# A change to a kernel

A Trainium2 kernel in Tile. Each change is traced through the code before it is run; then its result is given, and at the end why.

## The inputs

From the reference program:

~~~python
D_MODEL = 2048
BATCH = 1
SEQ = 256
DEPTH = 1
MLA_HEADS = 8
QK_NOPE = 128
QK_ROPE = 64
V_HEAD = 128
Q_LORA = 512
KV_LORA = 512
ROPE_THETA = 10000.0
Q_BLOCK = 128
GDN_HEADS = 8
GDN_DK = 128
GDN_DV = 128
CONV_WIDTH = 4
CHUNK = 64
GDN_QK = GDN_HEADS * GDN_DK
GDN_V = GDN_HEADS * GDN_DV
CONV_CH = 2 * GDN_QK + GDN_V
D_FF = ((8 * D_MODEL // 3 + 255) // 256) * 256
EPS = 1e-6
IN_SIZES = (Q_LORA, KV_LORA, QK_ROPE, GDN_QK, GDN_QK, GDN_V, GDN_V, GDN_HEADS, GDN_HEADS, 2 * D_MODEL)
IN_WIDTH = Q_LORA + KV_LORA + QK_ROPE + 2 * GDN_QK + 2 * GDN_V + 2 * GDN_HEADS + 2 * D_MODEL
N_MIXERS = 3
EXPAND = 2
D_INNER = EXPAND * D_MODEL
CHUNK_2 = 128
A_GROUPS = 8
A_GROUP_DIM = D_INNER // A_GROUPS
B_GROUPS = 8
B_GROUP_DIM = D_INNER // B_GROUPS
POOL_WINDOWS = (2, 4, 8, 16)
C_GROUPS = len(POOL_WINDOWS)
C_GROUP_DIM = D_INNER // C_GROUPS
_drawn_inputs = setup_inputs
def setup_inputs(seed=0):
    out = dict(first_inputs(seed))
    for name, value in second_inputs(seed + 1).items():
        if name != "x":
            out[name + "_2"] = value
    return out
def setup_inputs(seed=0):
    import zlib
    import numpy as np
    out = dict(_drawn_inputs(seed))
    spreads = {}
    factors = {'b_ada': 5.264,
     'norm_mix': 8.0,
     'norm_ffn': 8.0,
     'q_a_norm': 8.0,
     'kv_a_norm': 8.0,
     'gdn_norm': 8.0,
     'a_v_gain_2': 6.228}
    for name, (base, spread) in spreads.items():
        noise = np.random.default_rng([zlib.crc32(name.encode()), seed]).standard_normal(out[name].shape)
        drawn = base * np.exp(spread * noise) if base else spread * noise
        out[name] = jnp.asarray(drawn.astype(out[name].dtype))
    for name, factor in factors.items():
        out[name] = (out[name] * factor).astype(out[name].dtype)
    return out
~~~

## The kernel

This version passes the check below. Parts that the changes do not touch are left out, as marked.

~~~python
import math
from collections import deque
from contextlib import ExitStack
import numpy as np
import concourse.bass as bass
import concourse.tile as tile
from concourse import mybir
from concourse._compat import with_exitstack
F32 = mybir.dt.float32
F32R = mybir.dt.float32r
I32 = mybir.dt.int32
AF = mybir.ActivationFunctionType
ALU = mybir.AluOpType
AX = mybir.AxisListType
PSUM = bass.MemoryType.PSUM
P = 128
T = 256
NT = T // P
D = 2048
KD = D // P
DFF = 5632
DIN = 4096
H = 8
EPS = 1e-6
NB = 512
NW = 64
NW2 = 5
BACKLOG = 2.5
C_C, C_NMIX, C_NFFN, C_QN, C_KVN, C_CONV, C_BS = 0, 16, 32, 48, 52, 56, 152
N_COLS = 160
K_ID, K_ONES, K_U, K_STRICT, K_AMASK, K_LEV, K_ROPE = 0, 128, 256, 384, 512, 896, 896 + 2 * 128
N_CONST = K_ROPE + 128
# ... lines 33 to 53 left out
def two_pi_parts():
    rest, parts = 2.0 * math.pi, []
    for _ in range(3):
        e = math.floor(math.log2(rest)) - 11
        part = math.floor(rest / 2.0 ** e) * 2.0 ** e
        parts.append(part)
        rest -= part
    return parts
class Pace:
    PER = {"PE": 0.0, "ACT": 0.00083, "DVE": 0.00105}
    def __init__(self):
        self.t = {"PE": 0.0, "ACT": 0.0, "DVE": 0.0, "POOL": 0.0, "SP": 0.0, "DMA": 0.0}
        self.written, self.read, self.alias = {}, {}, {}
        self.end = 0.0
    def key(self, ap):
        n = ap.tensor.name
        return self.alias.get(n, n)
    def op(self, eng, cost, reads, writes, after=0.0):
        start = self.t[eng]
        r, w = [self.key(a) for a in reads], [self.key(a) for a in writes]
        for k in r + w:
            end, by = self.written.get(k, (0.0, eng))
            if by != eng:
                start = max(start, end)
        for k in w:
            for by, end in self.read.get(k, {}).items():
                if by != eng:
                    start = max(start, end)
        end = start + cost
        self.t[eng] = end
        end += after
        for k in r:
            self.read.setdefault(k, {})[eng] = end
        for k in w:
            self.written[k] = end, eng
            self.read[k] = {}
        self.end = max(self.end, end)
        return end
class Paced:
    def __init__(self, engine, name, pace):
        self.engine, self.name, self.pace = engine, name, pace
    def __getattr__(self, what):
        fn = getattr(self.engine, what)
        def call(*args, **kw):
            aps = [a for a in list(args) + list(kw.values()) if hasattr(a, "tensor")]
            out = kw.get("out", aps[0])
            writes = [out] + ([kw["accum_out"]] if kw.get("accum_out") is not None else [])
            reads = [a for a in aps if all(a is not w for w in writes)]
            n = 1
            for d in out.shape[1:]:
                n *= d
            if what == "dma_start":
                nbytes = n * out.shape[0] * 4
                start = self.pace.t[self.name]
                self.pace.t["DMA"] = max(self.pace.t["DMA"], start)
                self.pace.op("DMA", max(nbytes / 360e3, 0.06), reads, writes, 2.0)
            elif self.name == "PE":
                if what == "transpose":
                    cost = 0.12
                elif aps[1].dtype == F32R:
                    cost = 0.0035 + n / 2400.0
                else:
                    cost = max(0.11, 0.03 + 4 * n / 2400.0)
                self.pace.op("PE", cost, reads, writes, 0.1)
            elif self.name == "POOL":
                self.pace.op("POOL", 0.5, reads, writes)
            elif self.name == "ACT":
                cost = 0.16 + 0.00066 * n + (0.1 if kw.get("accum_out") is not None else 0.0)
                self.pace.op("ACT", cost, reads, writes, 0.1)
            else:
                if what == "tensor_reduce":
                    n = 1
                    for d in kw["in_"].shape[1:]:
                        n *= d
                cost = 0.06 + 0.00105 * n
                if any(hasattr(kw.get(s), "tensor") for s in ("scalar", "scalar1", "scalar2")):
                    cost += 0.06
                elif what in ("tensor_scalar", "tensor_copy") and n > 64:
                    cost = 0.06 + 0.00053 * n
                self.pace.op("DVE", cost, reads, writes, 0.1)
            return fn(*args, **kw)
        return call
@with_exitstack
def block_kernel(ctx, tc, A):
    nc = tc.nc
    pace = Pace()
    pe, act, dve = Paced(nc.tensor, "PE", pace), Paced(nc.scalar, "ACT", pace), Paced(nc.vector, "DVE", pace)
    pool, sync = Paced(nc.gpsimd, "POOL", pace), Paced(nc.sync, "SP", pace)
    ctx.enter_context(tc.manual_schedule())
    cp = ctx.enter_context(tc.tile_pool(name="cp", bufs=1))
    sp = ctx.enter_context(tc.tile_pool(name="sp", bufs=1))
    wk = ctx.enter_context(tc.tile_pool(name="wk", bufs=1))
    first_phase = ExitStack()
    p1 = first_phase.enter_context(tc.tile_pool(name="p1", bufs=1))
    ps_g = ctx.enter_context(tc.tile_pool(name="ps_g", bufs=4, space=PSUM))
    ps_m = ctx.enter_context(tc.tile_pool(name="ps_m", bufs=4, space=PSUM))
    dr = ctx.enter_context(tc.tile_pool(name="dr", bufs=1, space=bass.MemoryType.DRAM))
    count = [0]
    second = []
    def name(s):
        count[0] += 1
        return f"{s}_{count[0]}"
    def wt(shape=(P, NB), dt=F32, s="w"):
        return wk.tile(list(shape), dt, tag="w", bufs=NW, name=name(s))
    def wt2(shape=(P, NB), dt=F32, s="w"):
        return second[0].tile(list(shape), dt, tag="w2", bufs=NW2, name=name(s))
    def small(n, s="s"):
        return cp.tile([P, n], F32, tag=f"small{n}", bufs=3 if n >= 64 else 10, name=name(s))
    def keep(shape, s, dt=F32):
        return cp.tile(list(shape), dt, tag=s, bufs=1, name=s)
    def bc(ap, n):
        return ap.unsqueeze(len(ap.shape)).broadcast_to(list(ap.shape) + [n])
    def mid(ap, n):
        return ap.unsqueeze(1).broadcast_to([ap.shape[0], n, ap.shape[1]])
    now = [0.0]
    banks_free = [0.0] * 4
    def mbank(shape=(P, NB)):
        assert banks_free
        banks_free.remove(min(banks_free))
        return ps_m.tile(list(shape), F32, tag="m", name=name("m"))
    def full(n=1):
        return sum(b <= now[0] for b in banks_free) < n
    def done(n=1):
        for _ in range(n):
            banks_free.append(pace.end)
    cols = keep([P, N_COLS], "cols")
    act.dma_start(out=cols, in_=A["cols"])
    con = keep([P, N_CONST], "con")
    act.dma_start(out=con, in_=A["const"])
    ident = con[:, K_ID:K_ID + P]
    ones = con[:, K_ONES:K_ONES + P]
    umask = con[:, K_U:K_U + P]
    strict = con[:, K_STRICT:K_STRICT + P]
    def rsqrt(m, n, s="rs", iters=3):
        t = cp.tile([P, n], I32, tag=f"rsi{n}", bufs=3, name=name("rsi"))
        y = small(n, s)
        a = small(n, "rsa")
        dve.tensor_scalar(out=t, in0=m.bitcast(I32), scalar1=1, scalar2=None, op0=ALU.logical_shift_right)
        dve.tensor_scalar(out=y.bitcast(I32), in0=t, scalar1=-1, scalar2=0x5F3759DF, op0=ALU.mult, op1=ALU.add)
        for _ in range(iters):
            dve.scalar_tensor_tensor(out=a, in0=y, scalar=-0.5, in1=y, op0=ALU.mult, op1=ALU.mult)
            dve.tensor_tensor(out=a, in0=a, in1=m, op=ALU.mult)
            dve.scalar_tensor_tensor(out=y, in0=a, scalar=1.5, in1=y, op0=ALU.add, op1=ALU.mult)
        return y
    def tanh_half(x, out):
        act.activation(out=out, in_=x, func=AF.Tanh, scale=0.5)
    def copy(out, x):
        act.activation(out=out, in_=x, func=AF.Copy)
    def split(src, s, alloc=None):
        alloc = alloc or wt
        h, l = alloc((P, 4, P), F32R, s + "h"), alloc((P, 4, P), F32R, s + "l")
        copy(h, src)
        dve.tensor_tensor(out=l, in0=src, in1=h.bitcast(F32), op=ALU.subtract)
        return h, l
    def tpose4(nat, n=4):
        b = mbank((P, 4, P))
        for k in range(n):
            pe.transpose(b[:, k, :], nat[:, k * P:(k + 1) * P] if len(nat.shape) == 2 else nat[:, k, :], ident)
        return b
    stream = deque()
    loaded = deque()
    ready = deque()
    RAW, AHEAD = 6, 4
    rings = {}
    def ring(x, s, n):
        rings[s] = rings.get(s, -1) + 1
        pace.alias[x.tensor.name] = f"{s}{rings[s] % n}"
    def load():
        while stream and len(loaded) < RAW:
            src, width, fn = stream.popleft()
            if src is None:
                loaded.append((None, fn))
                continue
            raw = sp.tile([P, 2, width], F32, tag="raw", bufs=RAW, name=name("raw"))
            ring(raw, "raw", RAW)
            sync.dma_start(out=raw, in_=src)
            loaded.append((raw, fn))
    def process():
        load()
        while loaded:
            raw, fn = loaded.popleft()
            if fn is not None:
                pace.end = 0.0
                fn(raw)
                load()
                continue
            h = sp.tile(list(raw.shape), F32R, tag="wh", bufs=AHEAD, name=name("wh"))
            l = sp.tile(list(raw.shape), F32R, tag="wl", bufs=AHEAD, name=name("wl"))
            ring(h, "wh", AHEAD)
            ring(l, "wl", AHEAD)
            copy(h, raw)
            dve.tensor_tensor(out=l, in0=raw, in1=h.bitcast(F32), op=ALU.subtract)
            ready.append((h, l))
            load()
            return
    late = []
    active = []
    ready_at = {}
    def spawn(g, first=False):
        ready_at[id(g)] = pace.end
        active.insert(0 if first else len(active), g)
    def spawn_first(g):
        spawn(g, True)
    def chains(force=False):
        if force:
            events = list(ready_at.values()) + banks_free + [pace.t["DVE"] - BACKLOG]
            events = [e for e in events if e > now[0]]
            now[0] = max(pace.t["PE"], min(events) if events else now[0])
        else:
            now[0] = pace.t["PE"]
        ran = True
        while ran:
            ran = False
            for g in list(active):
                if ready_at.get(id(g), 0.0) > now[0] or pace.t["DVE"] > now[0] + BACKLOG:
                    continue
                pace.end = 0.0
                r = next(g, "done")
                if r == "done":
                    active.remove(g)
                    del ready_at[id(g)]
                elif r != "wait":
                    ready_at[id(g)] = pace.end
                    ran = True
    def tick(mm):
        while len(ready) < AHEAD and (stream or loaded):
            process()
        now_, late[:] = late[:], []
        h, l = ready.popleft()
        mm(h, l, 0)
        for f in now_:
            pace.end = 0.0
            f()
        chains()
        mm(h, l, 1)
        chains()
    def idle():
        now_, late[:] = late[:], []
        for f in now_:
            pace.end = 0.0
            f()
        chains(True)
    def until(cond):
        n = 0
        while not cond():
            idle()
            n += 1
            assert n < 4000
    def settle():
        until(lambda: not late and not active)
    def gemm(units, stat, then, width=NB, u0=0):
        banks = [ps_g.tile([P, width], F32, tag="g", name=name("g")) for _ in range(NT)]
        for b in banks:
            ring(b, "g", 4)
        for u in range(units):
            for i in range(0, 4, 2):
                until(lambda: stat[u0 + u] is not None and None not in stat[u0 + u])
                def mm(h, l, k):
                    for t in range(NT):
                        xh, xl = stat[u0 + u][t]
                        first, last = u == 0 and i + k == 0, u == units - 1 and i + k == 3
                        pe.matmul(banks[t], xh[:, i + k, :], h[:, k, :], start=first, stop=False)
                        pe.matmul(banks[t], xh[:, i + k, :], l[:, k, :], start=False, stop=False)
                        pe.matmul(banks[t], xl[:, i + k, :], h[:, k, :], start=False, stop=last)
                tick(mm)
        late.append(lambda: then(banks))
    def to_stat(dst, t, nat, s, alloc=None):
        while full():
            yield "wait"
        b = tpose4(nat)
        yield 0.0
        dst[t] = split(b, s, alloc)
        done()
        yield 0.6
    w_m = A["w_in_m"]
    NFIRST = 12
    def first_src(b, u):
        return (A["w_in_s"] if b == "s" else w_m[b])[u]
    def weights(src):
        return [(src[u, i], src.shape[4], None) for u in range(src.shape[0]) for i in range(2)]
    acc = {}
    def ada_tile(n, late_):
        return wt((P, n), s="acc") if late_ else p1.tile([P, n], F32, tag="acc", bufs=2, name=name("acc"))
    def ada_start(a, row):
        pool.memset(a, 0.0)
        sync.dma_start(out=a[0:1], in_=row)
    def ada_add(a, raw, k):
        dve.scalar_tensor_tensor(out=a, in0=raw, scalar=cact[:, k:k + 1], in1=a, op0=ALU.mult, op1=ALU.add)
    def ada_first(u):
        def begin(_):
            a = ada_tile(2 * NB, False)
            acc["first", u] = a.rearrange("p (i n) -> p i n", i=2)
            ada_start(acc["first", u], A["b_ada"][0:2, u * NB:(u + 1) * NB].unsqueeze(0))
        def step(k):
            def fn(raw):
                ada_add(acc["first", u].rearrange("p i n -> p (i n)"), raw.rearrange("p i n -> p (i n)"), k)
            return fn
        def end(_):
            spawn(first_h(u))
        return ([(None, 0, begin)] + [(A["w_ada1"][u, k], NB, step(k)) for k in range(KD)]
                + ([(None, 0, end)] if u else []))
    def ada(chunk, late_, after):
        n = NB if late_ else 2 * NB
        def begin(_):
            while chunk in (4, 2) and {4: 3, 2: 4}[chunk] not in rows:
                chains(True)
            a = [ada_tile(n, late_) for _ in range(D // n)]
            acc[chunk, "t"] = a
            for j in range(D // n):
                ada_start(a[j], A["b_ada"][chunk:chunk + 1, j * n:(j + 1) * n])
            acc[chunk] = [a[j * NB // n][:, j * NB % n:j * NB % n + NB] for j in range(4)]
        def step(j, k):
            def fn(raw):
                if late_:
                    for i in range(2):
                        ada_add(acc[chunk][2 * j + i], raw[:, i, :], k)
                else:
                    ada_add(acc[chunk, "t"][j], raw.rearrange("p a b -> p (a b)"), k)
            return fn
        return ([(None, 0, begin)]
                + [(A["w_ada"][chunk - 2, j, k].rearrange("p (a b) -> p a b", a=2), NB, step(j, k))
                   for j in range(2) for k in range(KD)]
                + [(None, 0, lambda _: spawn_first(after(chunk)))])
    rows = {}
    def mod_rows(scale):
        def go(chunk):
            out = []
            for j in range(4):
                while full():
                    yield "wait"
                b = mbank()
                pe.matmul(b, ones, acc[chunk][j], start=True, stop=True)
                yield 0.0
                r = wt(s="modrow")
                act.activation(out=r, in_=b, func=AF.Copy, scale=scale)
                done()
                out.append(r)
                yield 0.0
            rows[chunk] = out
        return go
    def mod_cols(chunk):
        while full():
            yield "wait"
        b = mbank((P, KD))
        for k in range(KD):
            pe.matmul(b[:, k:k + 1], acc[chunk][k // 4][:, (k % 4) * P:(k % 4 + 1) * P], ones[:, 0:1],
                      start=True, stop=True)
        yield 0.0
        o = keep([P, KD], f"mod{chunk}")
        dve.tensor_copy(o, b)
        done()
        yield 0.1
        rows[chunk] = o
    def merge(main, side, upto):
        out, n = [], 0
        for i, e in enumerate(main):
            out.append(e)
            m = min(len(side), -(-(i + 1) * len(side) // upto))
            out += side[n:m]
            n = m
        return out + side[n:]
    first_blocks = ["s"] + list(range(NFIRST))
    FIRST_ORDER = ["s", 0, 1, 2, 3, 4, ("q", 0), 5, ("q", 1), 6, ("kv", 0), 7, ("kv", 2), 8, 9, 10, 11]
    SECOND_ORDER = [12, 13, ("q", 2), ("kv", 1), ("kv", 3), 14, 15, 16, 17]
    stream.extend(ada_first(0))
    for u in range(3):
        m = [e for b in first_blocks for e in weights(first_src(b, slice(u, u + 1)))]
        stream.extend(merge(m, ada_first(u + 1), 2 * NFIRST - 5))
    m = []
    for b in FIRST_ORDER:
        if isinstance(b, tuple):
            m += weights(A["w_u" + b[0]][b[1]])
        else:
            m += weights(first_src(b, slice(3, 4)))
    for b in SECOND_ORDER:
        m += weights(A["w_u" + b[0]][b[1]] if isinstance(b, tuple) else w_m[b])
    for j in range(4):
        m += weights(A["w_o_mla"][j])
    m += [e for j in range(4) for e in weights(A["w_o_gdn"][j])]
    m_o = [e for j in range(4) for e in weights(A["w_o"][j])]
    stream.extend(merge(m, ada(3, False, mod_cols) + ada(4, False, mod_cols) + ada(2, False, mod_rows(0.5)),
                        len(m) - 4))
    stream.extend(m_o)
    stream.extend(merge([e for j in range(2 * DFF // NB) for e in weights(A["w_gate_up"][j])],
                        ada(5, True, mod_rows(1.0)), 160))
    for j in range(4):
        stream.extend(weights(A["w_down"][j]))
    for j in range(24):
        stream.extend(weights(A["a_w_in"][j]))
    for j in range(4):
        stream.extend(weights(A["a_w_out"][j]))
    cact = keep([P, KD], "cact")
    tanh_half(cols[:, C_C:C_C + KD], cact)
    dve.tensor_scalar(out=cact, in0=cact, scalar1=0.5, scalar2=0.5, op0=ALU.mult, op1=ALU.add)
    dve.tensor_tensor(out=cact, in0=cact, in1=cols[:, C_C:C_C + KD], op=ALU.mult)
    xT = []
    for u in range(4):
        row = []
        for t in range(NT):
            x_ = wt((P, 4, P), s="xT")
            act.dma_start(out=x_, in_=A["xT"][:, u, t])
            row.append(x_)
        xT.append(row)
    pos = keep([P, NT], "pos", I32)
    act.dma_start(out=pos, in_=A["positions"])
    gnorm = keep([P, P], "gnorm")
    act.dma_start(out=gnorm, in_=A["gdn_norm"].broadcast_to([P, P]))
    headv = keep([P, 16], "headv")
    act.dma_start(out=headv, in_=A["headv"].broadcast_to([P, 16]))
    ssb = mbank((P, NT, P))
    for t in range(NT):
        for u in range(4):
            sq = wt((P, 4, P), s="sq")
            act.activation(out=sq, in_=xT[u][t], func=AF.Square)
            for k in range(4):
                pe.matmul(ssb[:, t, :], ones, sq[:, k, :], start=u == 0 and k == 0, stop=u == 3 and k == 3)
    def side(n):
        while n > 0:
            load()
            raw, fn = loaded.popleft()
            fn(raw)
            n -= raw is not None
    side(9)
    ms = wt((P, NT, P), s="ms")
    dve.tensor_scalar(out=ms, in0=ssb, scalar1=1.0 / D, scalar2=EPS, op0=ALU.mult, op1=ALU.add)
    done()
# ... lines 480 to 486 left out
    def scale_x(u):
        for t in range(NT):
            dve.tensor_tensor(out=xT[u][t], in0=xT[u][t], in1=mid(rsb[:, t, :], 4), op=ALU.mult)
    hT = [None] * 4
    def first_h(u):
        while full():
            yield "wait"
        b = mbank((P, 2, 4))
        for i in range(2):
            for k in range(4):
                pe.matmul(b[:, i, k:k + 1], acc["first", u][:, i, k * P:(k + 1) * P], ones[:, 0:1],
                          start=True, stop=True)
        yield 0.0
# ... lines 500 to 504 left out
        row = []
# ... lines 506 to 516 left out
    for _ in first_h(0):
# ... lines 518 to 520 left out
    def rope_tables():
        posf = small(NT, "posf")
        dve.tensor_copy(posf, pos)
        for t in range(NT):
# ... lines 525 to 544 left out
            dve.scalar_tensor_tensor(out=r, in0=con[:, K_ROPE + 64:K_ROPE + 128], scalar=2.0 * math.pi, in1=r,
                                     op0=ALU.mult, op1=ALU.add)
            dve.tensor_scalar(out=r, in0=r, scalar1=math.pi, scalar2=-math.pi, op0=ALU.min, op1=ALU.max)
            yield 1.0
        act.activation(out=rope, in_=rope, func=AF.Sin)
        yield 0.0
    def rotate(out, x, t, heads):
        sin = mid(rope[:, t, 0:32], heads)
        cos = mid(rope[:, t, 32:64], heads)
        x1, x2 = x[:, :, 0:32], x[:, :, 32:64]
        for o, a, b, op in ((out[:, :, 0:32], x1, x2, ALU.subtract), (out[:, :, 32:64], x2, x1, ALU.add)):
            tmp = wt((P, heads, 32), s="rt")
            dve.tensor_tensor(out=o, in0=a, in1=cos, op=ALU.mult)
            dve.tensor_tensor(out=tmp, in0=b, in1=sin, op=ALU.mult)
            dve.tensor_tensor(out=o, in0=o, in1=tmp, op=op)
            yield 1.0 if heads > 1 else 0.3
    part = {}
    zero = wt(s="zero")
    pool.memset(zero, 0.0)
    dblk = {}
    for g in range(4):
        for n in "mt":
            dblk[g, n] = dr.tile([P, 4 * P], F32, name=f"dblk{n}{g}")
            act.dma_start(out=dblk[g, n], in_=zero)
    def partial(b, u):
        width = 80 if b == "s" else NB
        def then(banks):
            for t in range(NT):
                if u == 0:
                    part[b, t] = wt((P, width), s="part")
                    copy(part[b, t], banks[t])
                else:
                    dve.tensor_tensor(out=part[b, t], in0=part[b, t], in1=banks[t], op=ALU.add)
        gemm(1, hT, then, width=width, u0=u)
    def last_quarter(b, then):
        def go(banks):
            for t in range(NT):
                dve.tensor_tensor(out=part[b, t], in0=part[b, t], in1=banks[t], op=ALU.add)
            then([part[b, t] for t in range(NT)])
        gemm(1, hT, go, width=80 if b == "s" else NB, u0=3)
    spawn(rope_tables())
    for u in range(3):
# ... lines 587 to 592 left out
    def k_pe():
        for t in range(NT):
            kp = wt((P, 2, 64), s="kp")
            yield from rotate(kp[:, 0:1, :], smallp[:, t, 0:64].unsqueeze(1), t, 1)
            dve.tensor_copy(kp[:, 1, :], kp[:, 0, :])
            yield 0.1
            while full():
                yield "wait"
            b = mbank((P, P))
            pe.transpose(b, kp.rearrange("p a b -> p (a b)"), ident)
            yield 0.0
            k_ = keep([P, P], f"kpT{t}")
# ... lines 605 to 614 left out
    def delta_gates():
# ... lines 616 to 626 left out
        act.activation(out=ab, in_=ab, func=AF.Exp)
        act.activation(out=ab, in_=ab, func=AF.Ln, bias=1.0)
        yield 0.2
        dve.scalar_tensor_tensor(out=a_, in0=a_, scalar=0.0, in1=ab, op0=ALU.max, op1=ALU.add)
        dve.scalar_tensor_tensor(out=gl, in0=a_, scalar=-1.0, in1=mid(ea, NT), op0=ALU.mult, op1=ALU.mult)
        dve.tensor_scalar(out=gnorm, in0=gnorm, scalar1=0.5, scalar2=None, op0=ALU.mult)
        yield 0.4
        while full():
            yield "wait"
        b = mbank((P, NT * H))
        pe.matmul(b, umask, gl.rearrange("p t h -> p (t h)"), start=True, stop=True)
        yield 0.0
# ... lines 639 to 643 left out
    def small_done(nat):
        for t in range(NT):
            dve.tensor_copy(smallp[:, t, :], nat[t])
        spawn(delta_gates())
        spawn(k_pe())
# ... lines 649 to 659 left out
        row = []
# ... lines 661 to 703 left out
    def spill(tiles, s):
        d = dr.tile([len(tiles), P, NB], F32, name=f"spill_{s}")
        for i, x in enumerate(tiles):
            sync.dma_start(out=d[i], in_=x)
        def back():
            out = [wt(s=s) for _ in tiles]
            for i, x in enumerate(out):
                sync.dma_start(out=x, in_=d[i])
            return out
        return back
# ... lines 714 to 717 left out
    def v_part(nat, half):
        cv = []
        if callable(nat):
            while len(quarters) < 1:
                yield "wait"
            nat = nat()
            yield 0.0
        yield from conv_block(nat, 16 + 4 * half, cv)
        for g in (2 * half, 2 * half + 1):
            while full() or not gates_done:
                yield "wait"
            b = mbank((P, NT, 2, P))
            for n in range(NT):
                for i in range(2):
                    pe.transpose(b[:, n, i, :], cv[g % 2][:, i, n * P:(n + 1) * P], ident)
            yield 0.0
            o = wt((P, NT, 2, P), s="vb")
# ... lines 735 to 742 left out
    def blocks16(ap):
        return [bass.AP(tensor=ap.tensor, offset=ap.offset + s * P, ap=[[16 * 4 * P + 16, 8], [4 * P, 16], [1, 16]])
                for s in range(4)]
    def solve16(half):
        bl, tm, tt = inv[half][:3]
        for i in range(1, 16):
            dve.tensor_tensor(out=tt[:, 0:i, 0:i], in0=tm[:, 0:i, 0:i].rearrange("p j c -> p c j"),
                              in1=bl[:, i, 0:i].unsqueeze(1).broadcast_to([64, i, i]), op=ALU.mult)
            dve.tensor_reduce(out=tm[:, i, 0:i], in_=tt[:, 0:i, 0:i], axis=AX.X, op=ALU.add, negate=True)
            if i % 4 == 3:
                yield 1.8
        dve.tensor_copy(tt, tm.rearrange("p a b -> p b a"))
        yield 0.2
        inv[half].append("solved")
    small_cache = {}
    quarters = []
    FLIGHT = 2
    def bc_small(tile3, hs):
        key = (id(tile3), hs.start)
        if key not in small_cache:
            s = cp.tile([P, NT, 2], F32, tag="scol", bufs=14, name=name("scol"))
            dve.tensor_copy(s, tile3[:, :, hs])
            small_cache[key] = s
        return bc(small_cache[key].rearrange("p a b -> p (a b)"), P)
    def flat(x):
        return x.rearrange("p a b c -> p (a b) c")
    def gdn(nat, g):
        S4 = (P, NT, 2, P)
        F4 = (P, 4, P)
        hs = slice(2 * g, 2 * g + 2)
        half, q = g // 2, g % 2
        while g - len(quarters) >= FLIGHT:
            yield "wait"
        if callable(nat):
            nat = nat()
            yield 0.0
        conv = conv_block(nat, 4 * g, cv := [])
        while not gates_done:
            yield "wait"
        yield next(conv)
        gu = wt(S4, s="gu")
        dve.tensor_tensor(out=flat(gu), in0=mid(umask, 4), in1=bc_small(gl, hs), op=ALU.mult)
        yield 0.6
        yield from conv
        qT, kT = cv
        while full():
            yield "wait"
        grow = mbank(F4)
        pe.matmul(grow.rearrange("p a c -> p (a c)"), ones, gu.rearrange("p a b c -> p (a b c)"),
                  start=True, stop=True)
        yield 0.0
# ... lines 794 to 799 left out
        while full():
            yield "wait"
        b = mbank(S4)
        for n in range(NT):
            for i in range(2):
                pe.transpose(b[:, n, i, :], kT[:, i, n * P:(n + 1) * P], ident)
        en = wt(F4, s="en")
        dve.tensor_scalar(out=en, in0=d, scalar1=0.0, scalar2=None, op0=ALU.max)
        dve.tensor_scalar(out=d, in0=d, scalar1=0.0, scalar2=None, op0=ALU.min)
        yield 0.6
# ... lines 810 to 833 left out
        b = tpose4(kn)
        bq = mbank((P, 4))
        for n in range(NT):
            for i in range(2):
                pe.matmul(bq[:, 2 * n + i:2 * n + i + 1], sq2[:, i, n * P:(n + 1) * P], ones[:, 0:1],
                          start=True, stop=True)
        kd = wt(F4, s="kd")
# ... lines 841 to 852 left out
        rq = cp.tile([P, 4], F32, tag="rq", bufs=4, name=name("rq"))
        dve.tensor_copy(rq, rsqrt(ss, 4, "rq"))
        yield 1.5
        while full():
            yield "wait"
        kk = mbank(F4)
        for s in range(4):
            pe.matmul(kk[:, s, :], knT[:, s, :], knT[:, s, :], start=True, stop=True)
        dve.tensor_tensor(out=d, in0=d, in1=mid(umask, 4), op=ALU.mult)
        yield 0.6
        L = wt(F4, s="L")
# ... lines 864 to 866 left out
        ld = dr.tile([P, 4 * P], F32, name=f"ld{g}")
        sync.dma_start(out=ld, in_=L.rearrange("p a b -> p (a b)"))
        while full():
            yield "wait"
        kq = mbank(F4)
        for n in range(NT):
            for i in range(2):
# ... lines 874 to 876 left out
        at = wt(F4, s="at")
        dve.tensor_tensor(out=at, in0=kq, in1=d, op=ALU.mult)
        done()
        if q == 0:
            inv[half] = [p1.tile([64, 16, 16], F32, tag=f"inv{i}", bufs=1, name=name("inv")) for i in range(3)]
            tm = inv[half][1]
            pool.memset(tm, 0.0)
            pool.memset(tm.rearrange("p a b -> p (a b)")[:, ::17], 1.0)
        while half not in inv:
            yield "wait"
        bl, tm, tt = inv[half][:3]
        yield 0.6
        for s, src in enumerate(blocks16(ld)):
            sync.dma_start(out=bl[32 * q + 8 * s:32 * q + 8 * s + 8], in_=src)
        inv[half].append("in")
        def masked(lev):
            o = wt(F4, s="Lb")
            dve.tensor_tensor(out=o, in0=L, in1=mid(con[:, K_LEV + lev * P:K_LEV + (lev + 1) * P], 4), op=ALU.mult)
            return o
        Lb = masked(0)
        yield 0.6
        if q == 1:
            while inv[half].count("in") < 2:
                yield "wait"
            yield from solve16(half)
        else:
            while "solved" not in inv[half]:
                yield "wait"
        Dm = wt(F4, s="Dm")
        Dt = wt(F4, s="Dt")
        for src, dst, n in ((tt, Dm, "m"), (tm, Dt, "t")):
            for s, o in enumerate(blocks16(dblk[g, n])):
                sync.dma_start(out=o, in_=src[32 * q + 8 * s:32 * q + 8 * s + 8])
        yield 0.0
        yield 0.0
        for src, dst, n in ((tt, Dm, "m"), (tm, Dt, "t")):
            sync.dma_start(out=dst.rearrange("p a b -> p (a b)"), in_=dblk[g, n])
        yield 0.0
        yield 0.0
        for lev in range(2):
            while full():
                yield "wait"
            X = mbank(F4)
# ... lines 920 to 930 left out
            Y = mbank(F4)
            for s in range(4):
                pe.matmul(Y[:, s, :], Dt[:, s, :], Xs[:, s, :], start=True, stop=True)
            Z = mbank(F4)
# ... lines 935 to 944 left out
        X = mbank((P, 4, hh))
# ... lines 946 to 954 left out
        Y = mbank((P, 4, hh))
# ... lines 956 to 960 left out
        yield 0.0
        while g not in vb or full(2):
            yield "wait"
        v_ = flat(vb[g])
        u = mbank((P, 2, P))
        for i in range(2):
            pe.matmul(u[:, i, :], Dm[:, i, :], v_[:, i, :], start=True, stop=True)
        w_ = mbank((P, 2, P))
        for i in range(2):
            pe.matmul(w_[:, i, :], kbg[:, i, :], Dm[:, 2 + i, :], start=True, stop=True)
# ... lines 971 to 979 left out
        S = mbank((P, 2, P))
# ... lines 981 to 988 left out
        while full():
            yield "wait"
        u = mbank((P, 2, P))
        for i in range(2):
            pe.matmul(u[:, i, :], Dm[:, 2 + i, :], v_[:, 2 + i, :], start=True, stop=False)
            pe.matmul(u[:, i, :], wT[:, i, :], S1[:, i, :], start=False, stop=True)
        yield 0.0
        copy(v1, u)
        done()
        yield 0.0
        while full():
            yield "wait"
        o = mbank(F4)
        for i in range(2):
            pe.matmul(o[:, i, :], at[:, i, :], u0[:, i, :], start=True, stop=True)
        for i in range(2):
            pe.matmul(o[:, 2 + i, :], qg[:, i, :], S1[:, i, :], start=True, stop=False)
            pe.matmul(o[:, 2 + i, :], at[:, 2 + i, :], v1[:, i, :], start=False, stop=True)
        yield 0.0
        sq = wt(F4, s="osq")
# ... lines 1009 to 1019 left out
        on = wt(F4, s="on")
        for s in range(4):
            act.activation(out=on[:, s, :], in_=o[:, s, :], func=AF.Copy, scale=r[:, s:s + 1])
        done()
        while half not in zz:
            yield "wait"
        z_ = zz[half]()
        yield 0.0
        yield 0.0
        for t in range(NT):
            if (half, t) not in ynat:
                ynat[half, t] = wt(F4, s="ynat")
            dve.tensor_tensor(out=ynat[half, t][:, 2 * q:2 * q + 2, :], in0=on[:, 2 * t:2 * t + 2, :],
# ... lines 1033 to 1036 left out
        if ynat[half, "n"] == 2:
            for t in range(NT):
                yield from to_stat(ybT[half], t, ynat[half, t], "yb")
    yaT = [[None] * NT for _ in range(2)]
    qpT = [None] * NT
    scale = float(192 ** -0.5)
    amask = con[:, K_AMASK:K_AMASK + 3 * P]
    def mla_natural(banks, r, s):
        out = []
        for t in range(NT):
            nat = wt(s=s)
            act.activation(out=nat, in_=banks[t], func=AF.Copy, scale=r[:, t:t + 1])
            out.append(nat)
        return out
    def transposed(nat, s, out):
        for t in range(NT):
            while full():
                yield "wait"
            b = tpose4(nat[t])
            yield 0.0
            o = wt((P, 4, P), s=s)
            copy(o, b)
            done()
            out.append(o)
            yield 0.0
    def q_pe(nat):
        for t in range(NT):
            r = wt(s="qpr")
            yield from rotate(r.rearrange("p (h d) -> p h d", h=H), nat[t].rearrange("p (h d) -> p h d", h=H), t, H)
            o = []
            while full():
# ... lines 1068 to 1076 left out
    def attention(hb):
        hi = [wt((P, 4, P), F32R, "yah") for _ in range(NT)]
        lo = [wt((P, 4, P), F32R, "yal") for _ in range(NT)]
        for i in range(4):
            h = 4 * hb + i
            r0 = 64 * (h % 2)
            while (full() or None in qpT or None in kpT or len(heads["q", hb]) < 2 or len(heads["k", hb]) < 2
                   or ("v", hb) not in heads):
                yield "wait"
            qn, kn, v = heads["q", hb], heads["k", hb], heads["v", hb]
            s = mbank((P, 3 * P))
            for j, (t, tk) in enumerate(((0, 0), (1, 0), (1, 1))):
                pe.matmul(s[:, j * P:(j + 1) * P], qn[t][:, i, :], kn[tk][:, i, :], start=True, stop=False)
                pe.matmul(s[:, j * P:(j + 1) * P], qpT[t][r0:r0 + 64, h // 2, :], kpT[tk][r0:r0 + 64, :],
                          start=False, stop=True)
            yield 0.0
            p = wt((P, 3 * P), s="p")
            dve.tensor_tensor(out=p, in0=s, in1=amask, op=ALU.add)
            done()
            mx = small(2, "mx")
            dve.tensor_reduce(out=mx[:, 0:1], in_=p[:, 0:P], axis=AX.X, op=ALU.max)
            dve.tensor_reduce(out=mx[:, 1:2], in_=p[:, P:3 * P], axis=AX.X, op=ALU.max)
            dve.tensor_scalar(out=mx, in0=mx, scalar1=-scale, scalar2=None, op0=ALU.mult)
            yield 1.2
            sm = small(2, "sm")
            for j, c in ((0, slice(0, P)), (1, slice(P, 3 * P))):
                act.activation(out=p[:, c], in_=p[:, c], func=AF.Exp, bias=mx[:, j:j + 1], scale=scale,
                               accum_out=sm[:, j:j + 1])
            yield 0.0
            dve.reciprocal(sm, sm)
            for j, c in ((0, slice(0, P)), (1, slice(P, 3 * P))):
                act.activation(out=p[:, c], in_=p[:, c], func=AF.Copy, scale=sm[:, j:j + 1])
            yield 0.1
# ... lines 1110 to 1117 left out
            while full():
                yield "wait"
            o = mbank((P, 2, P))
            pe.matmul(o[:, 0, :], v[0][:, i * P:(i + 1) * P], pT[:, 0, :], start=True, stop=True)
            pe.matmul(o[:, 1, :], v[0][:, i * P:(i + 1) * P], pT[:, 1, :], start=True, stop=False)
            pe.matmul(o[:, 1, :], v[1][:, i * P:(i + 1) * P], pT[:, 2, :], start=False, stop=True)
            yield 0.0
            for t in range(NT):
# ... lines 1126 to 1134 left out
    def z_block(half):
        def then(nat):
            def go():
                tiles = []
                for t in range(NT):
                    th = wt((P, 4, P), s="zth")
                    tanh_half(nat[t], th.rearrange("p a b -> p (a b)"))
                    yield 0.0
                    o = wt((P, 4, P), s="zz")
                    dve.scalar_tensor_tensor(out=o.rearrange("p a b -> p (a b)"),
                                             in0=th.rearrange("p a b -> p (a b)"),
                                             scalar=1.0, in1=nat[t], op0=ALU.add, op1=ALU.mult)
                    dve.tensor_tensor(out=o, in0=o, in1=mid(gnorm, 4), op=ALU.mult)
                    tiles.append(o.rearrange("p a b -> p (a b)"))
                    yield 1.2
                zz[half] = spill(tiles, f"z{half}")
                yield 0.0
            spawn(go())
        return then
    def gate_a(j):
        def then(nat):
            for t in range(NT):
                tanh_half(nat[t], nat[t])
                ma[j, t] = nat[t]
        return then
    def q_block(hb):
        def then(banks):
            heads["q", hb] = []
            spawn(transposed(mla_natural(banks, lora_r["cq"], "qn"), "qnT", heads["q", hb]))
        return then
    def k_block(hb):
        def then(banks):
            heads["k", hb] = []
            spawn(transposed(mla_natural(banks, lora_r["ck"], "kn"), "knT", heads["k", hb]))
        return then
    def v_block(hb):
        def then(banks):
            heads["v", hb] = mla_natural(banks, lora_r["ck"], "va")
            spawn(attention(hb))
        return then
    thens = {
        "s": small_done,
        0: lambda nat: spawn_first(lora(nat, C_QN, "cq", cqT)),
        1: lambda nat: spawn_first(lora(nat, C_KVN, "ck", ckT)),
        2: lambda nat: spawn(v_part(nat, 0)),
        3: lambda nat: spawn(gdn(nat, 0)),
# ... lines 1181 to 1191 left out
    def up_block(b):
        x, s = (cqT, "cq") if b[0] == "q" else (ckT, "ck")
        until(lambda: s in lora_r)
        gemm(1, x, thens[b])
    for b in FIRST_ORDER:
        if isinstance(b, tuple):
            up_block(b)
        else:
            last_quarter(b, thens[b])
    def gate_b(into, j):
        def then(banks):
            for t in range(NT):
                into[j, t] = wt(s="gate")
                tanh_half(banks[t], into[j, t])
        return then
    for b in SECOND_ORDER:
        if isinstance(b, tuple):
            up_block(b)
        else:
            gemm(4, hT, gate_b(ma, b - 10) if b < 14 else gate_b(gb, b - 14))
    def out_a(j):
        def then(banks):
            for t in range(NT):
                dve.scalar_tensor_tensor(out=ma[j, t], in0=ma[j, t], scalar=1.0, in1=banks[t],
                                         op0=ALU.add, op1=ALU.mult)
        return then
# ... lines 1218 to 1220 left out
    def out_b(j):
        def then(banks):
            for t in range(NT):
                dve.scalar_tensor_tensor(out=gb[j, t], in0=gb[j, t], scalar=1.0, in1=banks[t],
                                         op0=ALU.add, op1=ALU.mult)
                dve.tensor_tensor(out=gb[j, t], in0=gb[j, t], in1=ma[j, t], op=ALU.add)
                spawn_first(to_stat(mixT[j], t, gb[j, t], "mix"))
        return then
    for j in range(4):
        gemm(2, ybT, out_b(j))
    x1d = dr.tile([4, NT, P, NB], F32, name="x1d")
    ssn = keep([P, NT, 4], "ssn")
    x1T = [[None] * NT for _ in range(4)]
    until(lambda: 2 in rows)
    def x1_block(j, xin):
        def then(banks):
            for t in range(NT):
                tmp = wt(s="gm")
                dve.tensor_tensor(out=tmp, in0=banks[t], in1=rows[2][j], op=ALU.mult)
                dve.tensor_tensor(out=xin[t], in0=xin[t], in1=tmp, op=ALU.add)
                act.activation(out=tmp, in_=xin[t], func=AF.Square, accum_out=ssn[:, t, j:j + 1])
                spawn_first(go(t))
        def go(t):
            while full():
                yield "wait"
            b = tpose4(xin[t])
            sync.dma_start(out=x1d[j, t], in_=xin[t])
            yield 0.0
            o = wt((P, 4, P), s="x1T")
            copy(o, b)
            done()
            x1T[j][t] = o
            yield 0.0
# ... lines 1254 to 1264 left out
    def rms_cols(ss3, n=D):
        tot = small(NT, "tot")
        dve.tensor_reduce(out=tot, in_=ss3, axis=AX.X, op=ALU.add)
        dve.tensor_scalar(out=tot, in0=tot, scalar1=1.0 / n, scalar2=EPS, op0=ALU.mult, op1=ALU.add)
        return tot
# ... lines 1270 to 1280 left out
        row = []
# ... lines 1282 to 1291 left out
    second.append(ctx.enter_context(tc.tile_pool(name="wk2", bufs=1)))
    NF = DFF // NB
    aT = [[None] * NT for _ in range(NF)]
    sg = {}
    def gate_ff(j):
        def then(banks):
            for t in range(NT):
                sg[j, t] = wt(s="sg")
                act.activation(out=sg[j, t], in_=banks[t], func=AF.Silu)
        return then
    def up_ff(j):
        def then(banks):
            for t in range(NT):
                dve.tensor_tensor(out=sg[j, t], in0=sg[j, t], in1=banks[t], op=ALU.mult)
                spawn(to_stat(aT[j], t, sg[j, t], "aT", wt2 if 2 * j + t < 2 else wt))
        return then
# ... lines 1308 to 1312 left out
    yd = dr.tile([4, NT, P, NB], F32, name="yd")
    gT = [[None] * NT for _ in range(4)]
    def x2_block(j, x1, fn, an):
        def then(banks):
            for t in range(NT):
                tmp = wt(s="gd")
                dve.tensor_tensor(out=tmp, in0=banks[t], in1=rows[5][j], op=ALU.mult)
                dve.tensor_tensor(out=tmp, in0=tmp, in1=x1[t], op=ALU.add)
                spawn(go(t, tmp))
        def go(t, tmp):
            y = wt(s="y3")
            dve.tensor_tensor(out=y, in0=tmp, in1=fn, op=ALU.mult)
            ya_ = wt(s="y3a")
            dve.tensor_tensor(out=ya_, in0=y, in1=an, op=ALU.mult)
            yield 1.2
            act.activation(out=tmp, in_=tmp, func=AF.Square, accum_out=ssx[:, t, j:j + 1])
            act.activation(out=x1[t], in_=y, func=AF.Square, accum_out=ssy[:, t, j:j + 1])
            sync.dma_start(out=yd[j, t], in_=y)
            yield from to_stat(gT[j], t, ya_, "gT")
# ... lines 1332 to 1337 left out
        fn, an = wt(s="fn"), wt(s="an")
# ... lines 1339 to 1348 left out
    def norms():
        dve.tensor_copy(r3, rsqrt(rms_cols(ssx), NT, "rx"))
        m3 = small(NT, "m3")
        dve.tensor_reduce(out=m3, in_=ssy, axis=AX.X, op=ALU.add)
        dve.tensor_tensor(out=m3, in0=m3, in1=r3, op=ALU.mult)
        dve.tensor_tensor(out=m3, in0=m3, in1=r3, op=ALU.mult)
        dve.tensor_scalar(out=m3, in0=m3, scalar1=1.0 / D, scalar2=EPS, op0=ALU.mult, op1=ALU.add)
        dve.tensor_tensor(out=rg, in0=rsqrt(m3, NT, "rh"), in1=r3, op=ALU.mult)
    ssv = keep([P, NT, 8], "ssv")
    vn = {}
    def v_gm(g):
        def then(banks):
            if g == 0:
                norms()
            for t in range(NT):
                vn[g, t] = wt(s="vn")
                act.activation(out=vn[g, t], in_=banks[t], func=AF.Gelu_apprx_tanh, scale=rg[:, t:t + 1])
            for t in range(NT):
                sq = wt(s="vsq")
                act.activation(out=sq, in_=vn[g, t], func=AF.Square, accum_out=ssv[:, t, g:g + 1])
        return then
# ... lines 1370 to 1392 left out
    def u_gm(g):
        def then(banks):
            us = []
            for t in range(NT):
                us.append(wt(s="u"))
                act.activation(out=us[t], in_=banks[t], func=AF.Gelu_apprx_tanh, scale=rg[:, t:t + 1])
            def go():
                for t in range(NT):
                    while (g, t) not in sv:
                        yield "wait"
                    dve.scalar_tensor_tensor(out=sv[g, t], in0=sv[g, t], scalar=cols[:, C_BS + g:C_BS + g + 1],
                                             in1=us[t], op0=ALU.add, op1=ALU.mult)
                    yield 0.6
            spawn(go())
        return then
    def gate_gm(g):
        def then(banks):
            ss = []
            for t in range(NT):
                ss.append(wt(s="sg"))
                act.activation(out=ss[t], in_=banks[t], func=AF.Silu, scale=rg[:, t:t + 1])
            def go(t):
                dve.tensor_tensor(out=sv[g, t], in0=sv[g, t], in1=ss[t], op=ALU.mult)
                yield 0.6
                yield from to_stat(yT[g], t, sv[g, t], "yT")
            for t in range(NT):
                spawn(go(t))
# ... lines 1420 to 1428 left out
    xo = {}
    def o_block(j, yr, fn):
        def then(banks):
            for t in range(NT):
                o = yr[t]
                dve.scalar_tensor_tensor(out=o, in0=o, scalar=r3[:, t:t + 1], in1=banks[t], op0=ALU.mult, op1=ALU.add)
                sq = wt(s="osq")
                act.activation(out=sq, in_=o, func=AF.Square, accum_out=sso[:, t, j:j + 1])
                xo[j, t] = wt(s="xo")
                dve.tensor_tensor(out=xo[j, t], in0=o, in1=fn, op=ALU.mult)
        return then
    for j in range(4):
        fn = wt(s="fn2")
# ... lines 1442 to 1455 left out
def prepare(inputs):
    f = {k: np.asarray(v) for k, v in inputs.items()}
    def units(w, nb=NB):
        k, n = w.shape
        return w.reshape(k // (4 * P), 2, 2, P, n // nb, nb).transpose(4, 0, 1, 3, 2, 5)
    def col(v):
        return v.reshape(-1, P).T
# ... lines 1463 to 1508 left out
def kernel(**inputs):
# ... lines 1510 to 1513 left out
    for n, a in prepare(inputs).items():
        a = np.ascontiguousarray(a)
        arrays[f"in_{n}"] = a
        aps[n] = nc.dram_tensor(f"in_{n}", a.shape, mybir.dt.from_np(a.dtype), kind="ExternalInput").ap()
    aps["out"] = nc.dram_tensor("out_0", (NT, P, D), F32, kind="ExternalOutput").ap()
# ... lines 1519 to 1523 left out
~~~

## The check

Each version is built for the chip and then run in the instruction-level simulator with its race detector on. The run must end, and the outputs must be finite and agree with the reference within bounds. A version can fail by a data race, a semaphore race, a deadlock, NaN or inf, wrong values, a read of memory that it has not written, or a refusal by the build. The simulator fills memory that was never written with NaN and refuses most reads of bytes that still belong to an earlier tile. Tile gives a tile its slot at its first write; tiles of one tag take their slots in the order in which the code first writes them, while other ready work may be reordered; a deadlock over slots is found when the kernel is built.

## Change 1, to the kernel above

~~~diff
--- before.py
+++ after.py
@@ -113,7 +113,7 @@
                 elif aps[1].dtype == F32R:
                     cost = 0.0035 + n / 2400.0
                 else:
-                    cost = max(0.11, 0.03 + 4 * n / 2400.0)
+                    cost = max(0.11, 0.03 + 4 * n / 2400.0) / (4 if out.shape[0] == 1 else 1)
                 self.pace.op("PE", cost, reads, writes, 0.1)
             elif self.name == "POOL":
                 self.pace.op("POOL", 0.5, reads, writes)
@@ -214,12 +214,13 @@
     loaded = deque()
     ready = deque()
     RAW, AHEAD = 6, 4
+    held = [0]
     rings = {}
     def ring(x, s, n):
         rings[s] = rings.get(s, -1) + 1
         pace.alias[x.tensor.name] = f"{s}{rings[s] % n}"
     def load():
-        while stream and len(loaded) < RAW:
+        while stream and len(loaded) + held[0] < RAW:
             src, width, fn = stream.popleft()
             if src is None:
                 loaded.append((None, fn))
@@ -361,12 +362,12 @@
             acc[chunk, "t"] = a
             for j in range(D // n):
                 ada_start(a[j], A["b_ada"][chunk:chunk + 1, j * n:(j + 1) * n])
-            acc[chunk] = [a[j * NB // n][:, j * NB % n:j * NB % n + NB] for j in range(4)]
+            acc[chunk] = [(a[j * NB // n][:, j * NB % n:j * NB % n + NB], ones) for j in range(4)]
         def step(j, k):
             def fn(raw):
                 if late_:
                     for i in range(2):
-                        ada_add(acc[chunk][2 * j + i], raw[:, i, :], k)
+                        ada_add(acc[chunk][2 * j + i][0], raw[:, i, :], k)
                 else:
                     ada_add(acc[chunk, "t"][j], raw.rearrange("p a b -> p (a b)"), k)
             return fn
@@ -374,6 +375,40 @@
                 + [(A["w_ada"][chunk - 2, j, k].rearrange("p (a b) -> p a b", a=2), NB, step(j, k))
                    for j in range(2) for k in range(KD)]
                 + [(None, 0, lambda _: spawn_first(after(chunk)))])
+    def ada_pe(chunk, after):
+        st = {}
+        def begin(_):
+            while not banks_free:
+                chains(True)
+            st["b"] = mbank()
+            st["bias"] = wt(s="bias")
+            pool.memset(st["bias"], 0.0)
+            sync.dma_start(out=st["bias"][0:P:32, :], in_=A["b_ada"][chunk].rearrange("(j n) -> j n", j=4))
+        def step(j, k):
+            def fn(raw):
+                st[j] = raw
+                held[0] = 1 - j
+                if j == 1:
+                    for i in range(4):
+                        pe.matmul(st["b"][32 * i:32 * i + 1, :], cact[:, k:k + 1], st[i // 2][:, i % 2, :],
+                                  start=k == 0, stop=k == KD - 1)
+            return fn
+        def end(_):
+            spawn_first(go())
+        def go():
+            r = st["bias"]
+            for i in range(4):
+                s = slice(32 * i, 32 * i + 1)
+                dve.tensor_tensor(out=r[s, :], in0=st["b"][s, :], in1=r[s, :], op=ALU.add)
+            done()
+            acc[chunk, "rows"] = r
+            acc[chunk] = [(r[32 * i:32 * i + 1, :], ones[32 * i:32 * i + 1, :]) for i in range(4)]
+            yield 0.0
+            yield from after(chunk)
+        return ([(None, 0, begin)]
+                + [(A["w_ada"][chunk - 2, j, k].rearrange("p (a b) -> p a b", a=2), NB, step(j, k))
+                   for k in range(KD) for j in range(2)]
+                + [(None, 0, end)])
     rows = {}
     def mod_rows(scale):
         def go(chunk):
@@ -382,7 +417,8 @@
                 while full():
                     yield "wait"
                 b = mbank()
-                pe.matmul(b, ones, acc[chunk][j], start=True, stop=True)
+                x, o = acc[chunk][j]
+                pe.matmul(b, o, x, start=True, stop=True)
                 yield 0.0
                 r = wt(s="modrow")
                 act.activation(out=r, in_=b, func=AF.Copy, scale=scale)
@@ -394,13 +430,12 @@
     def mod_cols(chunk):
         while full():
             yield "wait"
-        b = mbank((P, KD))
-        for k in range(KD):
-            pe.matmul(b[:, k:k + 1], acc[chunk][k // 4][:, (k % 4) * P:(k % 4 + 1) * P], ones[:, 0:1],
-                      start=True, stop=True)
+        b = mbank((P, 4, 4))
+        for k in range(4):
+            pe.matmul(b[:, :, k], acc[chunk, "rows"][:, k * P:(k + 1) * P], ident[:, ::32], start=True, stop=True)
         yield 0.0
         o = keep([P, KD], f"mod{chunk}")
-        dve.tensor_copy(o, b)
+        dve.tensor_copy(o, b.rearrange("p a b -> p (a b)"))
         done()
         yield 0.1
         rows[chunk] = o
@@ -431,7 +466,7 @@
         m += weights(A["w_o_mla"][j])
     m += [e for j in range(4) for e in weights(A["w_o_gdn"][j])]
     m_o = [e for j in range(4) for e in weights(A["w_o"][j])]
-    stream.extend(merge(m, ada(3, False, mod_cols) + ada(4, False, mod_cols) + ada(2, False, mod_rows(0.5)),
+    stream.extend(merge(m, ada_pe(3, mod_cols) + ada_pe(4, mod_cols) + ada_pe(2, mod_rows(0.5)),
                         len(m) - 4))
     stream.extend(m_o)
     stream.extend(merge([e for j in range(2 * DFF // NB) for e in weights(A["w_gate_up"][j])],
~~~

### Trace

1. Hunks in order.
   - Pace cost: divided by 4 when `out.shape[0] == 1`.
   - `held` joins the load limit on tag "raw" (6 slots).
   - `acc[chunk]` in `ada` becomes pairs `(slice, ones)`, and its late step takes `[0]`.
   - New `ada_pe`: one "m" PSUM bank and one "w" tile (`bias`) per chunk, M=1 matmuls at partitions 0, 32, 64, 96, then a DVE bias add.
   - `mod_rows` unpacks the pair.
   - `mod_cols` uses four strided matmuls.
   - Chunks 3, 4, 2 are streamed through `ada_pe`. The old wait on `rows` for chunks 4 and 2 goes with them.

2. Pace cost. In the printed code only the new matmuls have a one-partition output. The model decides only the trace order, since Tile makes the waits. A different order can change how many tiles are live, which step 9 takes up.

3. Can more than six raw tiles be live while one is held?
   - Start with six loaded. Popping j=0 leaves 5, `held[0] = 1`, and 5+1 is not below 6, so nothing is loaded.
   - A weight pop leaves 4. Its `copy` and `dve.tensor_tensor` are traced before `load()`, and 4+1 < 6 loads one. Live: 5 + 1 held = 6.
   - Popping j=1 leaves 4. The matmuls are traced, held becomes 0, and two are loaded, so 6 are live.
   - The order of slots does not matter if a freed slot is taken. The long-lived `hT` tiles share tag "w" with short ones in the passing code, so slots cannot be a strict ring.
   - Last trip k=15, j=1 sets held to 0. With held=1 an empty `loaded` still gets filled, so j=1 is always reached. `pace.alias` may name the wrong slot, which only alters estimates. `len(loaded) + held[0] < RAW` keeps it to six.

4. The matmuls in `step`.
   - lhsT is `cact[:, k:k+1]` [128,1], rhs is `st[i // 2][:, i % 2, :]` [128,512], out is [1,512] fp32, one full bank wide. Index i = 2j + half matches the old `acc[chunk][2 * j + i]`.
   - Four accumulation groups are open in one bank. Does the second `start` erase the first? The Trainium skill's PSUM page gives the cleared zone as the bank times the 32-partition quadrants written. i=0..3 write quadrants 0..3, so k=0 clears each one alone, and k=1..15 add.
   - All use the full 128 rows and differ only in column tile, which that page allows in one bank. Start partition 96 is a named column position in the skill's TensorE page.
   - `cact` is written before the first gemm, and this stream follows the first three quarters.

5. The bias tile. `pool.memset` writes all 128x512, then the DMA writes `[0:P:32, :]`, 4 rows of 512. The source `b_ada[chunk]` has 2048 values split by (j n), giving [4,512], shapes equal. The partition step is in dim 0, where the DMA takes partitions. The memset and DMA overlap in one tile, so Tile orders them. The remaining 124 rows are 0, not NaN.
   `go`: row 32i of PSUM plus row 32i of SBUF, in place, for i=0..3. There is one PSUM input and one SBUF input, and starts are on quadrants. The bank is read only in written rows. `done()` comes after the four reads.

6. `mod_cols`. lhsT is rows `[:, k*P:(k+1)*P]` [128,128], rhs is `ident[:, ::32]`, columns 0, 32, 64, 96, giving [128,4]. Out `b[:, :, k]` is [128,4] with step 4.
   - b[m,n,k] = rows[32n, 128k+m]. Flattened, the column is 4n+k.
   - The old column c took `acc[c // 4]`, part c % 4: equal. For n=2, k=3 the column is 11, old 11//4=2 and 11%4=3.
   - Each start clears the bank's bits, yet every column is written once and overwritten, so nothing is lost. All 16 columns are written before the copy. The zero rows from the memset keep the sum finite.

7. `mod_rows`. For chunk 2, o = `ones[32i:32i+1]` [1,128] and x = [1,512], both starting at 32i, K=1. The output is the row on all 128 partitions, as the full sum gave before.
   Can row tiles collide in a bank? Each j takes its own `mbank()` with a single matmul, and a reused bank is first read by ACT, so its release stands between. For chunk 5, `(a, ones)` gives the old product. `[0]` in the late step restores the slice. `ada_first` has its own `acc["first", u]` and is untouched.

8. Banks in the trace.
   - `begin` holds one bank through 32 side entries. `end` is followed at once by the next `begin` (function entries `continue` in `process`), so two can be held briefly: chunk 3's awaiting `go`, chunk 4's opened.
   - If `banks_free` is empty, `chains(True)` runs the generators. `go` is at the front and needs no bank before its `done()`, so two banks never stay taken.
   - In the steady state three remain. Printed demands are `full()` and `full(2)`, and the printed waits come after `done`. Around X, Y, Z and S the deciding lines are left out. Two banks plus one holder fit in three; a demand of four would stall `gemm(2, ybT)`, but none is printed.
   - The dropped wait protected two "acc" slots per chunk. The new path uses none for 3, 4 and 2, and every `st` is per chunk. Sharing is ruled out there.

9. "w" slots. The first `begin` is merged in early in the fourth quarter. Each chunk holds one bias tile until its columns or rows are made, so there is one extra, two for a short time, out of 64. At that start, `part` takes 13*2 = 26 and `hT` 4*2*2 = 16, so 42 plus transients. Later gdn and attention peaks depend on pacing and on left-out lines, so the total cannot be formed. Relief on DVE would tend to finish chains sooner. This stays an open risk of deadlock, not a finding.

10. Consumers of `rows`. `until(lambda: 2 in rows)` still stands for chunk 2. The consumers of 3 and 4 are in left-out lines. Chunks finish in stream order 3, 4, 2, but 3 and 4 generators could lag behind 2; they are spawned earlier, and later settling is not visible. `ada(5, True, ...)` keeps its shape, and its begin condition only concerns 4 and 2.

11. Weighing. No certain fault was met. The riskiest new access is four open accumulations in one bank, closed by `st["b"][32 * i:32 * i + 1, :]` keeping each in its own quadrant. The held raw tile is covered by the load limit. What remains is slot or bank exhaustion in unseen stretches, of which slot exhaustion would show as a deadlock. The forecast is that the version will pass.

Verdict before the run: it passes the check (chance of passing: 77 in 100).

### Result

The version passed the check.

## Why change 1 passed

A near version failed with a data race:

~~~text
PsumBankConflict: PSUM bank conflict (core 0): PE WRITE(m_888_3959) and the earlier PE WRITE(m_888_3959) both use PSUM bank 7, partitions 0-31, and nothing orders them: the earlier instruction is PE instruction #1739 and engine PE is only synchronized with PE instructions through #1718. PSUM collision: two Tensor Engine matmuls from different row tiles (stationary operands at SBUF partitions 0 and 32, tiling mode 32x128) write the same PSUM bank quadrant (partitions 0-127 and 0-127) without ordering. The PE array runs different row tiles of one tiling mode concurrently; on trn2 this is NRT error 1004 (PSUM_COLLISION) at 4 or more fp32 columns per matmul and silently wrong sums at 1-2 columns [cut]
~~~

From that version to this one:

~~~diff
--- before.py
+++ after.py
@@ -114,5 +114,5 @@
                     cost = 0.0035 + n / 2400.0
                 else:
-                    cost = max(0.11, 0.03 + 4 * n / 2400.0)
+                    cost = max(0.11, 0.03 + 4 * n / 2400.0) / (4 if out.shape[0] == 1 else 1)
                 self.pace.op("PE", cost, reads, writes, 0.1)
             elif self.name == "POOL":
@@ -383,4 +383,5 @@
             st["b"] = mbank()
             st["bias"] = wt(s="bias")
+            pool.memset(st["bias"], 0.0)
             sync.dma_start(out=st["bias"][0:P:32, :], in_=A["b_ada"][chunk].rearrange("(j n) -> j n", j=4))
         def step(j, k):
@@ -401,4 +402,5 @@
                 dve.tensor_tensor(out=r[s, :], in0=st["b"][s, :], in1=r[s, :], op=ALU.add)
             done()
+            acc[chunk, "rows"] = r
             acc[chunk] = [(r[32 * i:32 * i + 1, :], ones[32 * i:32 * i + 1, :]) for i in range(4)]
             yield 0.0
@@ -429,11 +431,10 @@
         while full():
             yield "wait"
-        b = mbank((P, KD))
-        for k in range(KD):
-            x, o = acc[chunk][k // 4]
-            pe.matmul(b[:, k:k + 1], x[:, (k % 4) * P:(k % 4 + 1) * P], o[:, 0:1], start=True, stop=True)
+        b = mbank((P, 4, 4))
+        for k in range(4):
+            pe.matmul(b[:, :, k], acc[chunk, "rows"][:, k * P:(k + 1) * P], ident[:, ::32], start=True, stop=True)
         yield 0.0
         o = keep([P, KD], f"mod{chunk}")
-        dve.tensor_copy(o, b)
+        dve.tensor_copy(o, b.rearrange("p a b -> p (a b)"))
         done()
         yield 0.1
~~~

The place most easily broken is `mod_cols`, which takes four bias rows lying at partitions 0, 32, 64 and 96 and puts sixteen columns into one bank. The near version did it with one-row matmuls, `x, o = acc[chunk][k // 4]`, into `b[:, k:k + 1]`. At k=3 the operands start at partition 0, at k=4 at partition 32: two row tiles, all 128 output partitions, one bank, nothing ordering them. The message names exactly row tiles 0 and 32. The pair is likely k=3 and k=4 or a neighbour of it; the instruction's k is not printed.

The rule stands in the message and in the Trainium skill's PSUM page: different row tiles may not write one bank at once, and software must order them.

This version contracts over all 128 partitions: `acc[chunk, "rows"][:, k * P:(k + 1) * P]` against `ident[:, ::32]`, so all four matmuls share one full-height tile and the identity picks the rows. That makes the other 124 rows operands, hence `pool.memset(st["bias"], 0.0)`; without it the matmuls would read rows that this tile has not written, which the simulator refuses (not run).

`mod_rows` keeps one-row operands, but writes one matmul per bank, and the ACT read precedes `done()`. The accumulation in `ada_pe` uses 128 rows and separate quadrants.

On a chip. No chip run of this version is shown, and a pass in the simulator leaves that open.

The trace in hindsight. Steps 4, 6 and 7 together decided it: full-height operands in `ada_pe` and `mod_cols`, one bank per matmul in `mod_rows`. Step 6 proved the indices and the has_written bits but never asked about row tiles there; step 4 settled that question for `ada_pe` and step 7 for `mod_rows`.

Step 8 is false in "`end` is followed at once by the next `begin`": the side list has 3 × 34 = 102 entries and `upto` is larger (the first and second orders alone give 34 + 54 main entries, `w_o_gdn` 16 more, `w_o_mla` at least 8, less 4), so `merge` puts at most one side entry after each main entry, and a weight entry stands between.

Steps 8, 9 and 10 leaned on left-out lines; the pass settles their doubts for the simulator's build and run.

To carry over. When matmul operands move to single rows at partitions 0, 32, 64 and 96, check for each output bank whether matmuls from different row tiles write it unordered; if they are widened to 128 rows instead, check that the unused rows are written.
